# A change to a kernel

A Trainium2 kernel in Tile for eight cores. Each change is traced through the code before it is run; then its result is given, and at the end why.

## The inputs

From the reference program:

~~~python
D_MODEL = 1024
BATCH = 1
SEQ = 2048
DEPTH = 1
D_MIX = D_MODEL
SB_HEADS = 8
SB_HEAD_DIM = 64
SB_WIDTH = SB_HEADS * SB_HEAD_DIM
DF_HEADS = 4
DF_HEAD_DIM = 64
DF_V_DIM = 2 * DF_HEAD_DIM
DF_QK_WIDTH = DF_HEADS * 2 * DF_HEAD_DIM
DF_WIDTH = DF_HEADS * DF_V_DIM
IN_COLS = 4 * SB_WIDTH + 2 * DF_QK_WIDTH + 2 * DF_WIDTH
BLOCK_Q = 128
EPS = 1e-6
kernel_name = "hybrid_stickbreak_diffattn_adaln_block"
_drawn_inputs = setup_float32
def setup_float32(seed: int = 0) -> dict:
    key = jax.random.key(0)
    ks = jax.random.split(key, 16)
    f32 = jnp.float32
    d = D_MODEL
    return {
        "x": jax.random.normal(ks[0], (BATCH, SEQ, d), f32),
        "c": jax.random.normal(ks[1], (BATCH, d), f32),
        "norm_g": 1.0 + 0.02 * jax.random.normal(ks[2], (DEPTH, d), f32),
        "w_ada": 0.5 * d ** -0.5 * jax.random.normal(ks[3], (DEPTH, d, 3 * d), f32),
        "b_ada": 0.01 * jax.random.normal(ks[4], (DEPTH, 3 * d), f32),
        "w_in": d ** -0.5 * jax.random.normal(ks[5], (DEPTH, d, IN_COLS), f32),
        "q_norm_g": 1.0 + 0.02 * jax.random.normal(ks[6], (DEPTH, DF_HEAD_DIM), f32),
        "k_norm_g": 1.0 + 0.02 * jax.random.normal(ks[7], (DEPTH, DF_HEAD_DIM), f32),
        "lambda_q1": 0.1 * jax.random.normal(ks[8], (DEPTH, DF_HEAD_DIM), f32),
        "lambda_k1": 0.1 * jax.random.normal(ks[9], (DEPTH, DF_HEAD_DIM), f32),
        "lambda_q2": 0.1 * jax.random.normal(ks[10], (DEPTH, DF_HEAD_DIM), f32),
        "lambda_k2": 0.1 * jax.random.normal(ks[11], (DEPTH, DF_HEAD_DIM), f32),
        "subln_g": 1.0 + 0.02 * jax.random.normal(ks[12], (DEPTH, DF_V_DIM), f32),
        "w_out": D_MIX ** -0.5 * jax.random.normal(ks[13], (DEPTH, D_MIX, d), f32),
    }
def setup_float32(seed=0):
    import zlib
    import numpy as np
    out = dict(_drawn_inputs(seed))
    spreads = {}
    factors = {'norm_g': 6.337,
     'b_ada': 6.082,
     'q_norm_g': 8.0,
     'k_norm_g': 8.0,
     'lambda_q1': 5.718,
     'lambda_k1': 64.0,
     'lambda_q2': 64.0,
     'subln_g': 36.298,
     'lambda_k2': 8.0}
    for name, (base, spread) in spreads.items():
        noise = np.random.default_rng([zlib.crc32(name.encode()), seed]).standard_normal(out[name].shape)
        drawn = base * np.exp(spread * noise) if base else spread * noise
        out[name] = __import__('jax').numpy.asarray(drawn.astype(out[name].dtype))
    for name, factor in factors.items():
        out[name] = (out[name] * factor).astype(out[name].dtype)
    return out
def setup_inputs():
    return {k: jnp.asarray(v).astype(jnp.bfloat16) for k, v in setup_float32(0).items()}
~~~

## The kernel

This version passes the check below.

~~~python
import math
import ml_dtypes
import numpy as np
import concourse.bass as bass
from concourse import mybir
from concourse.libnrt import TRN2_NUM_CORES_PER_NODE, PhysicalAddress, get_dma_mask_from_physical, logical_to_physical_core_id
AF = mybir.ActivationFunctionType
OP = mybir.AluOpType
AX = mybir.AxisListType
BF = mybir.dt.bfloat16
FH = mybir.dt.float16
F32 = mybir.dt.float32
ALL = ("core_a", "core_b", "hbm")
GROUPS = [list(range(8))]
NEG = -1.0e30
EPS = 1e-6
LAM_INIT = 0.8 - 0.6 * math.exp(0.0)
NW = 576
C_SQ, C_SK, C_DQ, C_DK, C_SV, C_SG, C_DG, C_DV = 0, 64, 128, 192, 256, 320, 384, 448
def input_shard_spec():
    return {"w_ada": (None, None, ALL), "b_ada": (None, ALL)}
def _tables():
    i = np.arange(128)
    r, c = i[:, None], i[None, :]
    ident = (r == c).astype(np.float32)
    m_ge = np.where(r >= c, NEG, 0.0)
    m_gt = np.where(r > c, NEG, 0.0)
    m_lt = np.where(c > r, NEG, 0.0)
    bft = np.stack([ident, m_ge, m_gt, m_lt, -m_ge], 1).astype(ml_dtypes.bfloat16)
    tri = (r >= c).astype(np.float32)
    dmat = (r == c - 1).astype(np.float32) - ident
    edge = ((r == 127) & (c == 0)).astype(np.float32)
    shift = (r == c - 1).astype(np.float32)
    ones = np.ones((128, 128), np.float32)
    fht = np.stack([ident, tri, 0.5 * dmat, 0.5 * edge, 0.5 * shift, ones], 1).astype(np.float16)
    s = np.arange(2048)
    slope = np.stack([(2.0 ** (-2.0 * (core // 2 + 1))) * s for core in range(8)]).astype(np.float16)
    parity = np.array([[1.0 - core % 2, core % 2] for core in range(8)], np.float32)
    return bft, fht, slope, parity
def kernel(tc, ins, outs):
    nc = tc.nc
    out = outs[0]
    x, w_in, w_out, w_ada = ins["x"], ins["w_in"], ins["w_out"], ins["w_ada"]
    bft_np, fht_np, slope_np, par_np = _tables()
    bft_d = nc.inline_tensor(bft_np, name="tab_bf")
    fht_d = nc.inline_tensor(fht_np, name="tab_fh")
    slope_d = nc.inline_tensor(slope_np, name="tab_slope")
    par_d = nc.inline_tensor(par_np, name="tab_par")
    mm = nc.tensor.matmul
    ET = mybir.EngineType
    with (
        tc.sbuf_pool(name="const", bufs=1) as cp,
        tc.sbuf_pool(name="work", bufs=2) as wp,
        tc.sbuf_pool(name="work4", bufs=4) as wp4,
        tc.sbuf_pool(name="works", bufs=10) as wps,
        tc.psum_pool(name="big", bufs=6) as pb,
        tc.psum_pool(name="acc", bufs=1) as pa,
        tc.manual_schedule(engines={ET.Activation, ET.PE, ET.DVE, ET.Pool}),
    ):
        pid = nc.sync.partition_id()
        pid2, pidm = pid // 2, pid % 2
        def big(dtype=F32, shape=(128, 512)):
            return pb.tile(list(shape), dtype, tag="big", name="big")
        pre = tc.sbuf_pool(name="pre", bufs=1)
        pp = pre.__enter__()
        bft = cp.tile([128, 5, 128], BF, name="bft")
        fht = cp.tile([128, 6, 128], FH, name="fht")
        xo = pp.tile([128, 2, 1024], BF, name="xo")
        wa = pp.tile([128, 8, 384], BF, name="wa")
        W = pp.tile([128, 8, NW], BF, name="W")
        cT = cp.tile([128, 8], BF, name="cT")
        ba = cp.tile([128, 3], BF, name="ba")
        ng = cp.tile([128, 8], BF, name="ng")
        w3 = w_in[0, :, :].rearrange("(k p) c -> p k c", p=128)
        def load_x(h, eng, p):
            for c in (2 * h, 2 * h + 1):
                eng.dma_start(out=xo[(c % 2) * 64 : (c % 2) * 64 + 64, h, :], in_=x[0, bass.ds(p * 64 + c * 512, 64), :])
        load_x(0, nc.sync, pid)
        nc.sync.dma_start(out=wa[:], in_=w_ada[0, :, :].rearrange("(k p) c -> p k c", p=128))
        nc.scalar.dma_start(out=cT[:], in_=ins["c"][0, :].rearrange("(k p) -> p k", p=128), allow_slow_non_contiguous=True)
        nc.scalar.dma_start(out=ba[:], in_=ins["b_ada"][0, :].rearrange("(k p) -> p k", p=128), allow_slow_non_contiguous=True)
        nc.scalar.dma_start(out=fht[:, 0, :], in_=fht_d[:, 0, :])
        for c0, src in ((C_SQ, 0), (C_SK, 512), (C_DQ, 2048), (C_DK, 2560)):
            nc.sync.dma_start(out=W[:, :, c0 : c0 + 64], in_=w3[:, :, bass.ds(pid * 64 + src, 64)])
        nc.sync.dma_start(out=ng[:], in_=ins["norm_g"][0, :].rearrange("(k p) -> p k", p=128), allow_slow_non_contiguous=True)
        apid = nc.scalar.partition_id()
        apid2, apidm = apid // 2, apid % 2
        def second_loads():
            load_x(1, nc.scalar, apid)
            for c0, width, src in ((C_SV, 64, apid * 64 + 1024), (C_SG, 64, apid * 64 + 1536), (C_DV, 128, apid2 * 128 + 3072), (C_DG, 64, apid * 64 + 3584)):
                nc.scalar.dma_start(out=W[:, :, c0 : c0 + width], in_=w3[:, :, bass.ds(src, width)])
            nc.scalar.dma_start(out=fht[:, 1:6, :], in_=fht_d[:, 1:6, :])
            nc.scalar.dma_start(out=bft[:], in_=bft_d[:])
        QA = cp.tile([128, 2048], FH, name="QA")
        KA = cp.tile([128, 2048], FH, name="KA")
        qT = cp.tile([128, 2048], FH, name="qT")
        kT = cp.tile([128, 2048], FH, name="kT")
        phalf = cp.tile([128, 8], F32, name="phalf")
        nc.vector.memset(phalf[:], -0.5)
        warm = cp.tile([128, 1], F32, name="warm")
        nc.scalar.activation(warm[:], phalf[:, 0:1], AF.Square)
        gq = cp.tile([64, 2], BF, name="gq")
        nc.sync.dma_start(out=gq[:, 0:1], in_=ins["q_norm_g"][0, :].unsqueeze(1))
        nc.sync.dma_start(out=gq[:, 1:2], in_=ins["k_norm_g"][0, :].unsqueeze(1))
        lamv = cp.tile([128, 4, 64], BF, name="lamv")
        for i, n in enumerate(("lambda_q1", "lambda_k1", "lambda_q2", "lambda_k2")):
            nc.sync.dma_start(out=lamv[:, i, :], in_=ins[n][0:1, :].broadcast_to([128, 64]))
        for t in (KA, QA, qT, kT):
            nc.vector.memset(t[64:128, :], 0.0)
        nc.gpsimd.memset(KA[96:97, :], 1.0)
        nc.gpsimd.memset(QA[64:65, :], 1.0)
        Y = cp.tile([128, 16, 584], FH, name="Y")
        nc.vector.memset(Y[:, :, NW : NW + 8], 1.0)
        onf = cp.tile([128, 128], F32, name="onf")
        nc.vector.memset(onf[:], 1.0)
        nc.sync.dma_start(out=KA[64:65, :], in_=slope_d[bass.ds(pid, 1), :])
        subg = cp.tile([128, 64], BF, name="subg")
        nc.sync.dma_start(out=subg[:], in_=ins["subln_g"][0:1, bass.ds(pidm * 64, 64)].broadcast_to([128, 64]))
        par = cp.tile([128, 2], F32, name="par")
        nc.sync.dma_start(out=par[:], in_=par_d[bass.ds(pid, 1), :].broadcast_to([128, 2]))
        ident, m_ge, m_gt, m_lt, p_ge = (bft[:, i, :] for i in range(5))
        identh, tri, dmat, edge, shift, ones = (fht[:, i, :] for i in range(6))
        small = cp.tile([128, 3], F32, name="small")
        pm = big()
        for j in range(3):
            for k in range(8):
                mm(pm[:, j : j + 1], wa[:, k, j * 128 : (j + 1) * 128], cT[:, k : k + 1], start=k == 0, stop=k == 7)
        ss = cp.tile([128, 2], F32, name="ss")
        rr = cp.tile([128, 2], F32, name="rr")
        xs = pp.tile([128, 2, 1024], FH, name="xs")
        xTo = pp.tile([128, 4, 8, 64], FH, name="xTo")
        xT = [cp.tile([128, 8, 8, 64], FH, name=f"xT{c}") for c in range(4)]
        alls = cp.tile([128, 8, 3], F32, name="alls")
        def prep(h):
            sq = pp.tile([128, 1024], BF, name=f"sqx{h}")
            nc.scalar.activation(sq[:], xo[:, h, :], AF.Square, accum_out=ss[:, h : h + 1])
            nc.vector.tensor_scalar(ss[:, h : h + 1], ss[:, h : h + 1], 1.0 / 1024, EPS, OP.mult, OP.add)
            nc.gpsimd.tensor_tensor(rr[:, h : h + 1], ss[:, h : h + 1], phalf[:, 0:1], OP.pow)
            nc.vector.tensor_scalar_mul(xs[:, h, :], xo[:, h, :], rr[:, h : h + 1])
        def prep_t(h):
            tp = big(FH, (128, 8, 128))
            for k in range(8):
                nc.tensor.transpose(tp[:, k, :], xs[:, h, k * 128 : (k + 1) * 128], identh)
            tv = tp[:].rearrange("p k (t s) -> p t k s", t=2)
            nc.vector.tensor_copy(xTo[:, 2 * h, :, :], tv[:, 0, :, :])
            nc.scalar.copy(xTo[:, 2 * h + 1, :, :], tv[:, 1, :, :])
        nc.vector.tensor_tensor(small[:], pm[:, 0:3], ba[:], OP.add)
        prep(0)
        prep_t(0)
        mod = cp.tile([128, 24], F32, name="mod")
        A = cp.tile([128, 8], F32, name="A")
        shb = pp.tile([128, 8, 128], FH, name="shb")
        Wp = cp.tile([128, 8, NW], FH, name="Wp")
        bias = cp.tile([128, NW], F32, name="bias")
        accn = [0]
        def acc_bank():
            accn[0] += 1
            return pa.tile([128, 512], F32, name="accA" if accn[0] % 2 else "accB")
        QK, VG = (0, 256), (256, NW)
        def proj(b, part, fill=()):
            a, e = part
            c, i = b // 4, b % 4
            ps = acc_bank()
            fill = list(fill)
            for k in range(8):
                lt = xT[c][:, k, 2 * i : 2 * i + 2, :].rearrange("p r s -> p (r s)")
                mm(ps[:, 0 : e - a], lt, Wp[:, k, a:e], start=k == 0, stop=k == 7)
                if k % 2 and fill:
                    fill.pop(0)()
            nc.vector.tensor_tensor(Y[:, b, a:e], ps[:, 0 : e - a], bias[:, a:e], OP.add)
            for u in fill:
                u()
        def fold(part, groups):
            a, e = part
            pbias = big()
            for c0, width in groups:
                for k in range(8):
                    mm(pbias[:, c0 - a : c0 - a + width], shb[:, k, :], W[:, k, c0 : c0 + width], start=k == 0, stop=k == 7)
            for k in range(8):
                nc.vector.tensor_scalar_mul(Wp[:, k, a:e], W[:, k, a:e], A[:, k : k + 1])
            (nc.vector.tensor_copy if part == QK else nc.scalar.copy)(bias[:, a:e], pbias[:, 0 : e - a])
        ns, yns = {}, {}
        gqk = cp.tile([64, 1], F32, name="gqk")
        def norms_a(c, hf):
            yq = Y[:, 4 * c + 2 * hf : 4 * c + 2 * hf + 2, C_DQ : C_DQ + 128]
            if hf == 0:
                ns[c] = wp.tile([128, 8], F32, name="s2n")
            sq = wp.tile([128, 2, 128], F32, name="sqn")
            nc.vector.tensor_tensor(sq[:], yq, yq, OP.mult)
            s1 = wp.tile([128, 4], F32, name="s1n")
            nc.vector.tensor_reduce(s1[:], sq[:].rearrange("p b (j d) -> p (b j) d", j=2), AX.X, OP.add)
            nc.vector.tensor_scalar(s1[:], s1[:], 1.0 / 64, EPS, OP.mult, OP.add)
            nc.gpsimd.tensor_tensor(ns[c][:, 4 * hf : 4 * hf + 4], s1[:], phalf[:, 0:4], OP.pow)
        def norms_b(c):
            bs = slice(4 * c, 4 * c + 4)
            yn = yns[c] = wp.tile([128, 4, 2, 64], FH, name="yn")
            nc.vector.tensor_tensor(
                yn[:], Y[:, bs, C_DQ : C_DQ + 128].rearrange("p b (j d) -> p b j d", j=2),
                ns[c][:].rearrange("p (b j) -> p b j", j=2).unsqueeze(3).broadcast_to([128, 4, 2, 64]), OP.mult,
            )
        def transposes(c):
            q0 = c * 512
            yn = yns[c]
            tp = big(FH, (128, 8, 128))
            for i in range(4):
                nc.tensor.transpose(tp[:, 4 + i, :], Y[:, 4 * c + i, C_SQ : C_SQ + 128], identh)
            for i in range(4):
                nc.tensor.transpose(tp[:, i, :], yn[:, i, :, :].rearrange("p j d -> p (j d)"), identh)
            tpf = tp[:].rearrange("p a s -> p (a s)")
            nc.scalar.mul(qT[0:64, q0 : q0 + 512], tpf[0:64, 512:1024], 0.125)
            nc.scalar.copy(kT[0:64, q0 : q0 + 512], tpf[64:128, 512:1024])
            nc.vector.tensor_scalar_mul(QA[0:64, q0 : q0 + 512], tpf[0:64, 0:512], gqk[:])
            nc.vector.tensor_copy(KA[0:64, q0 : q0 + 512], tpf[64:128, 0:512])
        with tc.collective(replica_groups=GROUPS, shared_outs=[alls[:]] + [t[:] for t in xT], sems=5) as cc:
            def gather(c):
                cc.remote_dma_broadcast_einops(xT[c][:], xTo[:, c, :, :], remote_sem=cc.sems[c], repeat="R p k s -> S p k R s")
            cc.remote_dma_broadcast_einops(alls[:], small[:], remote_sem=cc.sems[4], repeat="R p f -> S p R f")
            gather(0)
            cc.wait_inc(cc.sems[4], 16, acquire=[alls[:]])
            gather(1)
            second_loads()
            nc.vector.tensor_copy(mod[:].rearrange("p (r j) -> p r j", j=3), alls[:])
            nc.vector.tensor_scalar_add(A[:], mod[:, 8:16], 1.0)
            nc.vector.tensor_tensor(A[:], A[:], ng[:], OP.mult)
            nc.vector.tensor_copy(shb[:], mod[:, 0:8].unsqueeze(2).broadcast_to([128, 8, 128]))
            fold(QK, ((C_SQ, 64), (C_SK, 64), (C_DQ, 64), (C_DK, 64)))
            cc.wait_inc(cc.sems[0], 16, acquire=[xT[0][:]])
            cc.wait_inc(cc.sems[1], 16, acquire=[xT[1][:]])
            proj(0, QK)
            proj(1, QK)
            norms_a(0, 0)
            proj(2, QK)
            prep(1)
            proj(3, QK)
            norms_a(0, 1)
            proj(4, QK)
            proj(5, QK)
            fold(VG, ((C_SV, 64), (C_SG, 64), (C_DV, 128), (C_DG, 64)))
            norms_b(0)
            prep_t(1)
            gather(2)
            gather(3)
            norms_a(1, 0)
            nc.vector.scalar_tensor_tensor(gqk[:], gq[:, 0:1], 0.125, gq[:, 1:2], OP.mult, OP.mult)
            proj(6, QK)
            transposes(0)
            proj(7, QK)
            norms_a(1, 1)
            cc.wait_inc(cc.sems[2], 16, acquire=[xT[2][:]])
            cc.wait_inc(cc.sems[3], 16, acquire=[xT[3][:]])
        lp = cp.tile([128, 2, 64], F32, name="lp")
        nc.vector.tensor_tensor(lp[:], lamv[:, 0::2, :], lamv[:, 1::2, :], OP.mult)
        ls = cp.tile([128, 2], F32, name="ls")
        nc.vector.tensor_reduce(ls[:], lp[:], AX.X, OP.add)
        nc.vector.tensor_scalar_min(ls[:], ls[:], 88.0)
        le, lam, nlam, kap, fac, epsk, thr = (cp.tile([128, 2 - (n > 0)], F32, name=f"dc{n}") for n in range(7))
        def head_constants():
            nc.scalar.activation(le[:], ls[:], AF.Exp)
            v = nc.vector
            return [
                lambda: v.scalar_tensor_tensor(lam[:], le[:, 0:1], LAM_INIT, le[:, 1:2], OP.add, OP.subtract),
                lambda: v.tensor_scalar_mul(nlam[:], lam[:], -1.0),
                lambda: v.tensor_tensor(kap[:], lam[:], nlam[:], OP.max),
                lambda: v.tensor_scalar_max(kap[:], kap[:], 1.0),
                lambda: v.reciprocal(kap[:], kap[:]),
                lambda: v.scalar_tensor_tensor(fac[:], nlam[:], par[:, 1:2], par[:, 0:1], OP.mult, OP.add),
                lambda: v.tensor_tensor(fac[:], fac[:], kap[:], OP.mult),
                lambda: v.tensor_scalar(epsk[:], kap[:], kap[:], EPS, OP.mult, OP.mult),
                lambda: v.tensor_scalar_mul(thr[:], kap[:], 2.0**60),
                lambda: v.tensor_scalar_max(epsk[:], epsk[:], 1.0e-30),
                lambda: v.tensor_scalar(thr[:], thr[:], thr[:], 2.0, OP.mult, OP.mult),
            ]
        pre.__exit__(None, None, None)
        late = tc.sbuf_pool(name="late", bufs=1, reuse_waits="tile")
        lp_ = late.__enter__()
        wr = lp_.tile([128, 8, 512], BF, name="wr")
        xr = cp.tile([128, 4, 512], BF, name="xr")
        def late_loads():
            nc.scalar.dma_start(out=wr[:], in_=w_out[0, :, :].rearrange("(k p) c -> p k c", p=128)[:, :, bass.ds(apidm * 512, 512)])
            for c in range(4):
                nc.scalar.dma_start(out=xr[:, c, :], in_=x[0, bass.ds(apid2 * 128 + c * 512, 128), bass.ds(apidm * 512, 512)])
        dv = cp.tile([128, 16, 64], FH, name="dv")
        Gs = [cp.tile([128, 4, 128], FH, name=f"Gs{i}") for i in range(2)]
        send = [lp_.tile([128, 4, 2, 256], FH, name=f"send{i}") for i in range(2)]
        send_f = send[1][:].rearrange("p j t f -> p (j t f)")
        send_d = send_f[:, 0:1536].rearrange("p (j t f) -> p j t f", t=2, f=192)
        send_s = send_f[:, 1536:2048].rearrange("p (j t f) -> p j t f", t=2, f=64)
        sps = [cp.tile([128, 1280 + 2048 * c], FH, name=f"sp{c}") for c in range(4)]
        recv = [xT[2 + c // 2][:, 4 * (c % 2) : 4 * (c % 2) + 4, :, :].rearrange("p a k s -> p (a k s)").rearrange("p (r f) -> p r f", f=256) for c in range(4)]
        recv_f = recv[3].rearrange("p r f -> p (r f)")
        recv_d = recv_f[:, 0:1536].rearrange("p (r f) -> p r f", f=192)
        recv_s = recv_f[:, 1536:2048].rearrange("p (r f) -> p r f", f=64)
        full = [xT[c % 2][:].rearrange("p r k s -> p r (k s)").bitcast(BF) for c in range(4)]
        def sp_view(c, i):
            f = max(0, i - 4 * c)
            base = i * 512 if f == 0 else 4 * c * 512 + sum(512 - 128 * g for g in range(f))
            return sps[c][:, base : base + 512 - 128 * f], f
        def vdiff(c):
            pd = big()
            for i in range(4):
                b = 4 * c + i
                o = pd[:, i * 64 : i * 64 + 64]
                mm(o, dmat, Y[:, b, C_SV : C_SV + 64], start=True, stop=b == 0)
                if b > 0:
                    mm(o, edge, Y[:, b - 1, C_SV : C_SV + 64], start=False, stop=True)
            nc.scalar.copy(dv[:, 4 * c : 4 * c + 4, :], pd[:, 0:256].rearrange("p (b d) -> p b d", d=64))
        def scores(c, i, lhs, rhs, kk, mask):
            f = max(0, i - 4 * c)
            ps = big()
            diag = i >= 4 * c
            mm(ps[:, 128 * f : 512], lhs[0:kk, i * 128 : i * 128 + 128], rhs[0:kk, c * 512 + 128 * f : c * 512 + 512], start=True, stop=not diag)
            if diag:
                mm(ps[:, 128 * f : 128 * f + 128], ident, mask, start=False, stop=True)
            return ps, f
        def sp_unit(c, i):
            ps, f = scores(c, i, kT, qT, 128, m_ge)
            nc.scalar.activation(sp_view(c, i)[0], ps[:, 128 * f : 512], AF.Softplus)
        def max_units(c):
            mx = wp.tile([128, 4, 4], F32, name="mx")
            units = []
            def unit(i, t):
                b = 4 * c + i
                nk = (b + 1) * 128
                s0 = t * 512
                w = min(512, nk - s0)
                last = s0 + w == nk
                ps = big()
                mm(ps[:, 0:w], QA[0:96, b * 128 : b * 128 + 128], KA[0:96, s0 : s0 + w], start=True, stop=not last)
                if last:
                    mm(ps[:, w - 128 : w], ident, m_lt, start=False, stop=True)
                nc.vector.tensor_reduce(mx[:, i, t : t + 1], ps[:, 0:w], AX.X, OP.max)
            negm = wp.tile([128, 4], FH, name="negm")
            def fin_a():
                m1 = wp.tile([128, 4], F32, name="m1")
                nc.vector.tensor_reduce(m1[:], mx[:, :, 0 : c + 1], AX.X, OP.max)
                nc.vector.tensor_scalar_mul(negm[:], m1[:], -1.0)
            def fin_b():
                pr = big()
                for i in range(4):
                    mm(pr[:, i * 128 : i * 128 + 128], negm[:, i : i + 1].broadcast_to([128, 128]), identh, start=True, stop=True)
                nc.vector.tensor_copy(QA[96:97, c * 512 : c * 512 + 512], pr[96:97, :])
            for i in range(4):
                for t in range(c + 1):
                    units.append(lambda i=i, t=t: unit(i, t))
            return units, fin_a, fin_b
        def fill_units(c):
            sp = [lambda i=i: sp_unit(c, i) for i in range(4 * c + 3, -1, -1)]
            mxu, fin_a, fin_b = max_units(c)
            units = []
            for a, b in zip(sp, mxu):
                units += [a, b]
            assert len(sp) == len(mxu)
            units.append(lambda: (fin_a(), after(1, fin_b)))
            return units
        subs = cp.tile([128, 64], F32, name="subs")
        nc.vector.tensor_scalar_mul(subs[:], subg[:], 0.5 * (1.0 - LAM_INIT))
        Wo = lp_.tile([128, 8, 512], FH, name="Wo")
        dg = lp_.tile([128, 4, 128], F32, name="dg")
        gb = lp_.tile([128, 512], F32, name="gb")
        def gate_a():
            gsel = cp.tile([128, 4], F32, name="gsel")
            nc.vector.tensor_scalar_mul(gsel[:], mod[:, 16:20], par[:, 0:1])
            nc.vector.scalar_tensor_tensor(gsel[:], mod[:, 20:24], par[:, 1:2], gsel[:], OP.mult, OP.add)
            for k in range(4):
                nc.vector.tensor_scalar_mul(dg[:, k, :], ident, gsel[:, k : k + 1])
        def gate_b():
            pg = big()
            for k in range(4):
                mm(pg[:, k * 128 : k * 128 + 128], onf[:], dg[:, k, :], start=True, stop=True)
            nc.scalar.copy(gb[:], pg[:])
        def gate_c():
            for k in range(8):
                nc.gpsimd.tensor_tensor(Wo[:, k, :], wr[:, k, :], gb[:], OP.mult)
        def run(n):
            for u in queue[:n]:
                u()
            del queue[:n]
        sums = {}
        def sum_unit(c, i):
            if i == 0:
                return
            spv, f = sp_view(c, i)
            Sn = wps.tile([128, 512], FH, name="S")
            eng = nc.gpsimd if c < 2 else nc.vector
            if i == 4 * c + 3:
                eng.tensor_copy(Sn[:, 128 * f : 512], spv)
            else:
                So, sf = sums[c, i + 1]
                eng.tensor_tensor(Sn[:, 128 * sf : 512], So[:, 128 * sf : 512], spv[:, 128 * (sf - f) :], OP.add)
                if sf > f:
                    eng.tensor_copy(Sn[:, 128 * f : 128 * sf], spv[:, 0 : 128 * (sf - f)])
            sums[c, i] = (Sn, f)
        queue, deferred = [], []
        def step(b, part, n=0):
            proj(b, part, queue[:n])
            del queue[:n]
            for wait, u in list(deferred):
                if wait == 0:
                    u()
            deferred[:] = [(wait - 1, u) for wait, u in deferred if wait]
        def after(n, fn, *args):
            deferred.append((n, lambda: fn(*args)))
        def ready(c):
            transposes(c)
            after(0, lambda: queue.extend(fill_units(c)))
        queue.extend(fill_units(0))
        step(0, VG)
        norms_b(1)
        step(1, VG, 3)
        step(2, VG, 3)
        ready(1)
        step(3, VG, 3)
        after(0, vdiff, 0)
        late_loads()
        step(4, VG)
        gate_a()
        for b in (5, 6, 7):
            step(b, VG, 3)
        after(0, vdiff, 1)
        step(8, QK, 1)
        gate_b()
        step(9, QK, 1)
        norms_a(2, 0)
        step(10, QK, 1)
        step(11, QK, 1)
        norms_a(2, 1)
        step(8, VG, 2)
        step(9, VG, 2)
        norms_b(2)
        step(10, VG)
        ready(2)
        step(11, VG)
        gate_c()
        after(0, vdiff, 2)
        step(12, QK, 3)
        step(13, QK, 3)
        norms_a(3, 0)
        step(14, QK, 3)
        step(15, QK, 3)
        norms_a(3, 1)
        for u in [(c, i) for c in range(2) for i in range(4 * c + 3, -1, -1)]:
            sum_unit(*u)
        run(8)
        norms_b(3)
        run(4)
        transposes(3)
        step(12, VG)
        old = list(queue)
        rest = []
        mxu, fin_a, fin_b = max_units(3)
        for n in range(16):
            rest.append(lambda n=n: sp_unit(3, 15 - n))
            if n > 5 and n != 9:
                rest.append(mxu.pop(0))
        step(13, VG, len(old))
        queue.extend(rest)
        step(14, VG, 4)
        step(15, VG, 4)
        for n, u in enumerate(queue):
            u()
            if n == 3:
                vdiff(3)
        queue.clear()
        for _, u in deferred:
            u()
        mxu += [fin_a, lambda: None, fin_b]
        def gates(c):
            bs = slice(4 * c, 4 * c + 4)
            e = wp.tile([128, 4, 128], F32, name="e", bufs=1)
            nc.scalar.activation(e[:], Y[:, bs, C_SG : C_SG + 128], AF.Tanh, scale=0.5)
            nc.vector.scalar_tensor_tensor(Gs[c % 2][:], e[:], 1.0, Y[:, bs, C_SG : C_SG + 128], OP.add, OP.mult)
            dst = send_d[:, :, :, 128:192] if c == 3 else send[c % 2][:, :, :, 192:256]
            nc.vector.tensor_tensor(
                dst, Gs[c % 2][:, :, 64:128].unsqueeze(2).broadcast_to([128, 4, 2, 64]),
                subs[:].unsqueeze(1).unsqueeze(1).broadcast_to([128, 4, 2, 64]), OP.mult,
            )
        def stage_a(kind, c, i):
            if kind == "d":
                psd, f = scores(c, i, KA, QA, 97, m_gt)
                P = wp4.tile([128, 512], FH, name="P")
                nc.scalar.activation(P[:, 128 * f : 512], psd[:, 128 * f : 512], AF.Exp)
                return P, f
            spv, f = sp_view(c, i)
            first = i == 4 * c + 3
            pc = big()
            diag = i >= 4 * c
            mm(pc[:, 128 * f : 512], tri, spv, start=True, stop=first and not diag)
            if not first:
                So, sf = sums[c, i + 1]
                mm(pc[:, 128 * sf : 512], ones, So[:, 128 * sf : 512], start=False, stop=not diag)
            if diag:
                mm(pc[:, 128 * f : 128 * f + 128], ident, p_ge, start=False, stop=True)
            Wt = wp4.tile([128, 512], FH, name="Wt")
            nc.scalar.activation(Wt[:, 128 * f : 512], pc[:, 128 * f : 512], AF.Exp, scale=-1.0)
            return Wt, f
        accs = {}
        def stage_b(kind, c, i, res):
            P, f = res
            if kind == "d" and i == 4 * c + 3:
                accs["A"] = pa.tile([128, 512], F32, name="accA")
                accs["B"] = pa.tile([128, 512], F32, name="accB")
                accs["sA"] = accs["sB"] = False
            accA, accB = accs["A"], accs["B"]
            def acc_mm(bank, o, lhsT, rhs):
                st = not accs["s" + bank]
                accs["s" + bank] = True
                mm(o, lhsT, rhs, start=st, stop=False, skip_group_check=True)
            if kind == "d":
                for j in range(f, 4):
                    o = accB[:, j * 129 : j * 129 + 129] if j < 3 else accA[:, 256:385]
                    acc_mm("B" if j < 3 else "A", o, P[:, j * 128 : j * 128 + 128], Y[:, i, C_DV : C_DV + 129])
                return
            if i == 4 * c + 3:
                for j in range(4):
                    b = 4 * c + j
                    acc_mm("A", accA[:, j * 64 : j * 64 + 64], shift, Y[:, b, C_SV : C_SV + 64])
                    if b > 0:
                        acc_mm("A", accA[:, j * 64 : j * 64 + 64], edge, Y[:, b - 1, C_SV : C_SV + 64])
            for j in range(f, 4):
                acc_mm("A", accA[:, j * 64 : j * 64 + 64], P[:, j * 128 : j * 128 + 128], dv[:, i, :])
        def exchange(rv, sd):
            with tc.collective(replica_groups=GROUPS, shared_outs=[rv], sems=1) as cc:
                inc = cc.remote_dma_broadcast_einops(rv, sd.rearrange("p j t f -> p (j t) f"), remote_sem=cc.sems[0], rearrange="R p S f -> S p R f")
                cc.wait_inc(cc.sems[0], inc, acquire=[rv])
        def finalize_d(c, dst, aA, aB):
            rs = wp.tile([128, 4], F32, name="rs")
            nc.vector.reciprocal(rs[:, 0:3], aB.rearrange("p (b d) -> p b d", d=129)[:, :, 128])
            nc.vector.reciprocal(rs[:, 3:4], aA[:, 128:129])
            nc.vector.tensor_scalar_mul(rs[:], rs[:], fac[:])
            for j in range(4):
                src = (aB[:, j * 129 : j * 129 + 128] if j < 3 else aA[:, 0:128]).unsqueeze(1).broadcast_to([128, 2, 128])
                if c < 3 and j < 2:
                    nc.scalar.mul(dst[:, j, :, :], src, rs[:, j : j + 1])
                else:
                    nc.vector.tensor_scalar_mul(dst[:, j, :, :], src, rs[:, j : j + 1])
        def finalize_s(c, dst, aA):
            nc.vector.tensor_tensor(
                dst, aA.rearrange("p (b d) -> p b d", d=64).unsqueeze(2).broadcast_to([128, 4, 2, 64]),
                Gs[c % 2][:, :, 0:64].unsqueeze(2).broadcast_to([128, 4, 2, 64]), OP.mult,
            )
        def finalize(c):
            sd = send[c % 2]
            aS = wp.tile([128, 772], F32, name="aS", bufs=1)
            nc.vector.tensor_copy(aS[:, 0:385], accs["A"][:, 0:385])
            nc.scalar.copy(aS[:, 385:772], accs["B"][:, 0:387])
            finalize_d(c, sd[:, :, :, 64:192], aS[:, 256:385], aS[:, 385:772])
            finalize_s(c, sd[:, :, :, 0:64], aS[:, 0:256])
            exchange(recv[c], sd[:])
        final = []
        def final_cc():
            if not final:
                halves = [full[3].rearrange("p r (h f) -> p h r f", h=2)[:, h] for h in range(2)]
                bufs = [recv_d, recv_s, full[2]] + halves
                ctx = tc.collective(replica_groups=GROUPS, shared_outs=bufs, sems=5)
                final.extend((ctx, ctx.__enter__(), halves))
            return final[1]
        def last_exchange(rv, sd, sem):
            cc = final_cc()
            inc = cc.remote_dma_broadcast_einops(rv, sd.rearrange("p j t f -> p (j t) f"), remote_sem=cc.sems[sem], rearrange="R p S f -> S p R f")
            cc.wait_inc(cc.sems[sem], inc, acquire=[rv])
        def last_d():
            aS = wp.tile([128, 772], F32, name="aS", bufs=1)
            nc.vector.tensor_copy(aS[:, 256:385], accs["A"][:, 256:385])
            finalize_d(3, send_d[:, :, :, 0:128], aS[:, 256:385], accs["B"][:, 0:387])
            last_exchange(recv_d, send_d, 0)
        def last_s():
            finalize_s(3, send_s, accs["A"][:, 0:256])
            last_exchange(recv_s, send_s, 1)
        fins = [{} for _ in range(4)]
        def finish_norm(c):
            fin = fins[c]
            if c == 3:
                ro = recv_d.rearrange("p (h j) f -> p h j f", j=2)
                rg = ro[:, :, :, 128:192]
            else:
                rv = recv[c].rearrange("p (h j) f -> p h j f", j=2)
                ro, rg = rv[:, :, :, 64:192], rv[:, :, :, 192:256]
                sbm = fin["sbm"] = wp.tile([128, 8, 64], FH, name="sbm", bufs=1)
                nc.vector.tensor_copy(sbm[:], recv[c][:, :, 0:64])
            o = wp.tile([128, 4, 128], F32, name="o", bufs=1)
            nc.vector.tensor_tensor(o[:], ro[:, :, 0, 0:128], ro[:, :, 1, 0:128], OP.add)
            sq = wp.tile([128, 4, 128], F32, name="sq", bufs=1)
            s1 = wp.tile([128, 4], F32, name="s1")
            for i in range(4):
                if c == 3:
                    nc.vector.scalar_tensor_tensor(sq[:, i, :], o[:, i, :], 1.0 / 128, o[:, i, :], OP.mult, OP.mult, accum_out=s1[:, i : i + 1])
                else:
                    nc.scalar.activation(sq[:, i, :], o[:, i, :], AF.Square, scale=128.0**-0.5, accum_out=s1[:, i : i + 1])
            fin["x"] = (o, s1, rg)
        def finish_norm2(c):
            fin = fins[c]
            o, s1, rg = fin["x"]
            s2 = wp.tile([128, 4], F32, name="s2")
            nc.vector.tensor_scalar_add(s2[:], s1[:], epsk[:])
            s3 = wp.tile([128, 4], F32, name="s3")
            nc.gpsimd.tensor_tensor(s3[:], s2[:], phalf[:, 0:4], OP.pow)
            fin["y"] = (o, s1, s3, rg)
        def finish_mix(c):
            fin = fins[c]
            o, s1, s3, rg = fin["y"]
            nc.vector.scalar_tensor_tensor(s3[:], s1[:], thr[:], s3[:], OP.is_lt, OP.mult)
            mix = wp.tile([128, 4, 128], BF, name="mix", bufs=1)
            for i in range(4):
                nc.vector.scalar_tensor_tensor(
                    mix[:, i, :].rearrange("p (j d) -> p j d", j=2), o[:, i, :].rearrange("p (j d) -> p j d", j=2),
                    s3[:, i : i + 1], rg[:, i, :, :], OP.mult, OP.mult,
                )
            fin["mix"] = mix
        def finish_sb(c):
            fin = fins[c]
            tp = big(FH, (128, 4, 128))
            for i in range(4):
                sb = recv_s if c == 3 else fin["sbm"]
                nc.tensor.transpose(tp[:, i, :], sb[:, 2 * i : 2 * i + 2, :].rearrange("p j d -> p (j d)"), identh)
            mixT = wp.tile([128, 4, 128], FH, name="mixT", bufs=1)
            (nc.scalar.copy if c == 3 else nc.vector.tensor_copy)(mixT[:], tp[:])
            fin["T"] = mixT
        def finish_df(c):
            fin = fins[c]
            mix = fin["mix"]
            tpb = big(BF, (128, 4, 128))
            for i in range(4):
                nc.tensor.transpose(tpb[:, i, :], mix[:, i, :], ident)
            mixTb = wp.tile([128, 4, 128], BF, name="mixTb", bufs=1)
            nc.vector.tensor_copy(mixTb[:], tpb[:])
            fin["Tb"] = mixTb
        def out_sb(c):
            fin = fins[c]
            if c < 3:
                fin["po"] = big()
            for k in range(4):
                mm(fin["po"][:], fin["T"][:, k, :], Wo[:, k, :], start=k == 0, stop=False)
        def out_df(c):
            fin = fins[c]
            if c == 3:
                fin["po"] = pa.tile([128, 512], F32, name="accB")
            for k in range(4):
                mm(fin["po"][:], fin["Tb"][:, k, :], Wo[:, k + 4, :], start=c == 3 and k == 0, stop=k == 3)
            if c == 3:
                xd = fin["xd"] = wp.tile([128, 512], F32, name="xd", bufs=1)
                nc.vector.tensor_tensor(xd[:], fin["po"][:], xr[:, c, :], OP.add)
        node = TRN2_NUM_CORES_PER_NODE
        def route(arm):
            first = arm.logical % node - arm.logical % 8
            phys = [logical_to_physical_core_id(first + r, arm.node_id_4, trn_type="TRN2") for r in range(8)]
            masks = [get_dma_mask_from_physical(p, phys[0]) for p in phys]
            return arm.logical % 8, PhysicalAddress.from_phys(phys[0]), masks
        def to_rank0(pieces):
            cc = final_cc()
            sems = cc.sems[3:5]
            for arm in tc.SwitchCoreId([ET.Pool], n=4 * node):
                rank, pa, masks = route(arm)
                for (d, src), sem in zip(pieces, sems):
                    cc.remote_dma(d[:, rank, :], src, remote_sem=sem, pid=pa.pnc, routing_id=pa.rid, dma_engine_mask=masks[rank])
                for (d, _), sem in zip(pieces, sems):
                    if rank == 0:
                        cc.wait_inc(sem, sum(m.bit_count() for m in masks), acquire=[d])
            final[0].__exit__(None, None, None)
        def last_out():
            fin = fins[3]
            halves = []
            for h in range(2):
                cs = slice(h * 256, h * 256 + 256)
                po = big()
                for k in range(4):
                    mm(po[:, 0:256], fin["T"][:, k, :], Wo[:, k, cs], start=k == 0, stop=k == 3)
                res = wp.tile([128, 256], BF, name="resh")
                nc.vector.tensor_tensor(res[:], po[:, 0:256], fin["xd"][:, cs], OP.add)
                halves.append((final[2][h], res[:]))
            to_rank0(halves)
            for h, (d, _) in enumerate(halves):
                for t, eng in enumerate((nc.sync, nc.scalar)):
                    c0 = t * 512 + h * 256
                    eng.dma_start(
                        out=out[0, 3 * 512 : 4 * 512, c0 : c0 + 256].rearrange("(j p) f -> p j f", p=128),
                        in_=d.rearrange("p (j t) f -> p j t f", t=2)[:, :, t, :],
                    )
        def finish_out(c):
            fin = fins[c]
            po = fin["po"]
            res = wp.tile([128, 512], BF, name="res")
            nc.vector.tensor_tensor(res[:], po[:], xr[:, c, :], OP.add)
            fl = full[c]
            if c == 2:
                cc = final_cc()
                inc = cc.remote_dma_broadcast_einops(fl, res[:], remote_sem=cc.sems[2], repeat="R p f -> S p R f")
                fin["wait"] = lambda: cc.wait_inc(cc.sems[2], inc, acquire=[fl])
                return
            with tc.collective(replica_groups=GROUPS, shared_outs=[fl], sems=1) as cc:
                inc = cc.remote_dma_broadcast_einops(fl, res[:], remote_sem=cc.sems[0], repeat="R p f -> S p R f")
                cc.wait_inc(cc.sems[0], inc, acquire=[fl])
            write(c)
        def write(c):
            fl = full[c]
            nc.sync.dma_start(
                out=out[0, c * 512 : c * 512 + 512, :].rearrange("(j p) m -> p j m", p=128),
                in_=fl.rearrange("p (j t) f -> p j (t f)", t=2),
            )
        order = [(k, c, i) for c in range(3) for i in range(4 * c + 3, -1, -1) for k in "ds"]
        order += [(k, 3, i) for k in "ds" for i in range(15, -1, -1)]
        s_units = [(c, i) for k, c, i in order if k == "s"]
        LA, LS = 4, 5
        pend, later = {}, {}
        next_sum = 12
        consts = head_constants()
        def at(m, fn, *args):
            later.setdefault(m, []).append(lambda: fn(*args))
        for n in range(len(order) + LA):
            if n < len(order):
                k, c, i = order[n]
                if k == "s":
                    want = s_units.index((c, i)) + LS
                    while next_sum <= min(want, len(s_units) - 1):
                        sum_unit(*s_units[next_sum])
                        next_sum += 1
                if mxu and n >= 12 and n % 3 == 0:
                    mxu.pop(0)()
                pend[n] = stage_a(k, c, i)
                for fn in consts[:2]:
                    fn()
                del consts[:2]
                if k == "d" and i == (10 if c == 3 else 4 * c + 1):
                    gates(c)
            m = n - LA
            if m >= 0:
                k, c, i = order[m]
                stage_b(k, c, i, pend.pop(m))
                if c < 3 and i == 0 and k == "s":
                    finalize(c)
                    d = (22, 16, 8)[c]
                    steps = (0, 2, 3, 6, 7, 9, 11, 12)
                    fns = (finish_norm, finish_norm2, finish_sb, finish_mix, out_sb, finish_df, out_df, finish_out)
                    for t, fn in zip(steps, fns):
                        at(m + d + t, fn, c)
                if c == 3 and i == 0 and k == "d":
                    last_d()
                    for t, fn in ((6, finish_norm), (6, finish_norm2), (8, finish_mix)):
                        at(m + t, fn, 3)
                for fn in later.pop(m, []):
                    fn()
        last_s()
        fins[2]["wait"]()
        write(2)
        for m in sorted(later):
            for fn in later[m]:
                fn()
        finish_df(3)
        out_df(3)
        idle = big()
        for k in range(8):
            mm(idle[:], identh, Wo[:, k, :], start=True, stop=True)
        finish_sb(3)
        last_out()
        late.__exit__(None, None, None)
~~~

## The check

Each version is built for the chip and then run in the instruction-level simulator with its race detector on. The run must end, and the outputs must be finite and agree with the reference within bounds. A version can fail by a data race, a semaphore race, a deadlock, NaN or inf, wrong values, a read of memory that it has not written, or a refusal by the build. The simulator fills memory that was never written with NaN and refuses most reads of bytes that still belong to an earlier tile. Tile gives a tile its slot at its first write; tiles of one tag take their slots in the order in which the code first writes them, while other ready work may be reordered; a deadlock over slots is found when the kernel is built.

## Change 1, to the kernel above

~~~diff
--- before.py
+++ after.py
@@ -52,7 +52,7 @@
         tc.sbuf_pool(name="const", bufs=1) as cp,
         tc.sbuf_pool(name="work", bufs=2) as wp,
         tc.sbuf_pool(name="work4", bufs=4) as wp4,
-        tc.sbuf_pool(name="works", bufs=10) as wps,
+        tc.sbuf_pool(name="works", bufs=19) as wps,
         tc.psum_pool(name="big", bufs=6) as pb,
         tc.psum_pool(name="acc", bufs=1) as pa,
         tc.manual_schedule(engines={ET.Activation, ET.PE, ET.DVE, ET.Pool}),
@@ -136,6 +136,7 @@
             nc.scalar.activation(sq[:], xo[:, h, :], AF.Square, accum_out=ss[:, h : h + 1])
             nc.vector.tensor_scalar(ss[:, h : h + 1], ss[:, h : h + 1], 1.0 / 1024, EPS, OP.mult, OP.add)
             nc.gpsimd.tensor_tensor(rr[:, h : h + 1], ss[:, h : h + 1], phalf[:, 0:1], OP.pow)
+        def prep_x(h):
             nc.vector.tensor_scalar_mul(xs[:, h, :], xo[:, h, :], rr[:, h : h + 1])
         def prep_t(h):
             tp = big(FH, (128, 8, 128))
@@ -146,6 +147,7 @@
             nc.scalar.copy(xTo[:, 2 * h + 1, :, :], tv[:, 1, :, :])
         nc.vector.tensor_tensor(small[:], pm[:, 0:3], ba[:], OP.add)
         prep(0)
+        prep_x(0)
         prep_t(0)
         mod = cp.tile([128, 24], F32, name="mod")
         A = cp.tile([128, 8], F32, name="A")
@@ -235,6 +237,7 @@
             norms_a(0, 1)
             proj(4, QK)
             proj(5, QK)
+            prep_x(1)
             fold(VG, ((C_SV, 64), (C_SG, 64), (C_DV, 128), (C_DG, 64)))
             norms_b(0)
             prep_t(1)
@@ -381,7 +384,7 @@
                 return
             spv, f = sp_view(c, i)
             Sn = wps.tile([128, 512], FH, name="S")
-            eng = nc.gpsimd if c < 2 else nc.vector
+            eng = nc.gpsimd if c < 3 else nc.vector
             if i == 4 * c + 3:
                 eng.tensor_copy(Sn[:, 128 * f : 512], spv)
             else:
@@ -438,7 +441,7 @@
         step(14, QK, 3)
         step(15, QK, 3)
         norms_a(3, 1)
-        for u in [(c, i) for c in range(2) for i in range(4 * c + 3, -1, -1)]:
+        for u in [(c, i) for c in range(3) for i in range(4 * c + 3, -1, -1)]:
             sum_unit(*u)
         run(8)
         norms_b(3)
@@ -450,7 +453,7 @@
         mxu, fin_a, fin_b = max_units(3)
         for n in range(16):
             rest.append(lambda n=n: sp_unit(3, 15 - n))
-            if n > 5 and n != 9:
+            if n > 2:
                 rest.append(mxu.pop(0))
         step(13, VG, len(old))
         queue.extend(rest)
@@ -470,7 +473,7 @@
             nc.scalar.activation(e[:], Y[:, bs, C_SG : C_SG + 128], AF.Tanh, scale=0.5)
             nc.vector.scalar_tensor_tensor(Gs[c % 2][:], e[:], 1.0, Y[:, bs, C_SG : C_SG + 128], OP.add, OP.mult)
             dst = send_d[:, :, :, 128:192] if c == 3 else send[c % 2][:, :, :, 192:256]
-            nc.vector.tensor_tensor(
+            nc.gpsimd.tensor_tensor(
                 dst, Gs[c % 2][:, :, 64:128].unsqueeze(2).broadcast_to([128, 4, 2, 64]),
                 subs[:].unsqueeze(1).unsqueeze(1).broadcast_to([128, 4, 2, 64]), OP.mult,
             )
@@ -529,12 +532,9 @@
             nc.vector.tensor_scalar_mul(rs[:], rs[:], fac[:])
             for j in range(4):
                 src = (aB[:, j * 129 : j * 129 + 128] if j < 3 else aA[:, 0:128]).unsqueeze(1).broadcast_to([128, 2, 128])
-                if c < 3 and j < 2:
-                    nc.scalar.mul(dst[:, j, :, :], src, rs[:, j : j + 1])
-                else:
-                    nc.vector.tensor_scalar_mul(dst[:, j, :, :], src, rs[:, j : j + 1])
+                nc.vector.tensor_scalar_mul(dst[:, j, :, :], src, rs[:, j : j + 1])
         def finalize_s(c, dst, aA):
-            nc.vector.tensor_tensor(
+            (nc.gpsimd if c < 2 else nc.vector).tensor_tensor(
                 dst, aA.rearrange("p (b d) -> p b d", d=64).unsqueeze(2).broadcast_to([128, 4, 2, 64]),
                 Gs[c % 2][:, :, 0:64].unsqueeze(2).broadcast_to([128, 4, 2, 64]), OP.mult,
             )
@@ -578,14 +578,11 @@
                 sbm = fin["sbm"] = wp.tile([128, 8, 64], FH, name="sbm", bufs=1)
                 nc.vector.tensor_copy(sbm[:], recv[c][:, :, 0:64])
             o = wp.tile([128, 4, 128], F32, name="o", bufs=1)
-            nc.vector.tensor_tensor(o[:], ro[:, :, 0, 0:128], ro[:, :, 1, 0:128], OP.add)
+            (nc.gpsimd if c < 2 else nc.vector).tensor_tensor(o[:], ro[:, :, 0, 0:128], ro[:, :, 1, 0:128], OP.add)
             sq = wp.tile([128, 4, 128], F32, name="sq", bufs=1)
             s1 = wp.tile([128, 4], F32, name="s1")
             for i in range(4):
-                if c == 3:
-                    nc.vector.scalar_tensor_tensor(sq[:, i, :], o[:, i, :], 1.0 / 128, o[:, i, :], OP.mult, OP.mult, accum_out=s1[:, i : i + 1])
-                else:
-                    nc.scalar.activation(sq[:, i, :], o[:, i, :], AF.Square, scale=128.0**-0.5, accum_out=s1[:, i : i + 1])
+                nc.vector.scalar_tensor_tensor(sq[:, i, :], o[:, i, :], 1.0 / 128, o[:, i, :], OP.mult, OP.mult, accum_out=s1[:, i : i + 1])
             fin["x"] = (o, s1, rg)
         def finish_norm2(c):
             fin = fins[c]
@@ -613,7 +610,11 @@
                 sb = recv_s if c == 3 else fin["sbm"]
                 nc.tensor.transpose(tp[:, i, :], sb[:, 2 * i : 2 * i + 2, :].rearrange("p j d -> p (j d)"), identh)
             mixT = wp.tile([128, 4, 128], FH, name="mixT", bufs=1)
-            (nc.scalar.copy if c == 3 else nc.vector.tensor_copy)(mixT[:], tp[:])
+            if c == 3:
+                nc.vector.tensor_copy(mixT[:, 0:2, :], tp[:, 0:2, :])
+                nc.scalar.copy(mixT[:, 2:4, :], tp[:, 2:4, :])
+            else:
+                nc.vector.tensor_copy(mixT[:], tp[:])
             fin["T"] = mixT
         def finish_df(c):
             fin = fins[c]
@@ -701,7 +702,7 @@
         s_units = [(c, i) for k, c, i in order if k == "s"]
         LA, LS = 4, 5
         pend, later = {}, {}
-        next_sum = 12
+        next_sum = 24
         consts = head_constants()
         def at(m, fn, *args):
             later.setdefault(m, []).append(lambda: fn(*args))
@@ -728,7 +729,7 @@
                 if c < 3 and i == 0 and k == "s":
                     finalize(c)
                     d = (22, 16, 8)[c]
-                    steps = (0, 2, 3, 6, 7, 9, 11, 12)
+                    steps = (0, 3, 4, 7, 7, 9, 11, 12) if c < 2 else (0, 1, 3, 4, 6, 7, 9, 10)
                     fns = (finish_norm, finish_norm2, finish_sb, finish_mix, out_sb, finish_df, out_df, finish_out)
                     for t, fn in zip(steps, fns):
                         at(m + d + t, fn, c)
@@ -747,7 +748,7 @@
         finish_df(3)
         out_df(3)
         idle = big()
-        for k in range(8):
+        for k in range(5):
             mm(idle[:], identh, Wo[:, k, :], start=True, stop=True)
         finish_sb(3)
         last_out()
~~~

### Trace

1. The hunks, in order.
 - `works` goes from 10 to 19 slots of tag `S`, 1024 bytes each.
 - `prep` is split; `prep_x(h)` writes `xs` from `rr`. It is called after `prep(0)` and, for h=1, after `proj(5, QK)`.
 - `sum_unit` uses gpsimd for c < 3.
 - The early sum loop covers `range(3)`.
 - The fill of the last steps pops `mxu` for n > 2.
 - `gates` multiplies on gpsimd into `send`/`send_d`.
 - `finalize_d` uses DVE only; `finalize_s` uses gpsimd for c < 2.
 - `finish_norm`: `o` on gpsimd for c < 2, squares on DVE.
 - `finish_sb(3)` splits the copy of `tp` between DVE and ACT.
 - `next_sum` becomes 24; `steps` change; the `idle` loop has 5 trips.

2. Does SBUF still hold? Small tiles are rounded up to 32 bytes.
 - const: tables 1280+1536; QA, KA, qT, kT 16384; Y 18688; onf 512; xT 32768; Wp 9216; bias 2304; xr 4096; dv 2048; Gs 2048; sps 2560+6656+10752+14848 = 34816; lamv 512; lp 512; subs 256; subg 128; small tiles 864. Sum 127968.
 - work: sqn 2048, yn 2048, resh 1024, res 2048, e 2048, aS 3104, sbm 1024, o 2048, sq 2048, mix, mixT and mixTb 3072, xd 2048, small ones 640. Sum 23200.
 - work4 is 8192; works is 19 × 1024 = 19456.
 - The larger of the two scoped pools is pre: xo 4096, wa 6144, W 9216, sqx 4096, xs 4096, xTo 4096, shb 2048 = 33792. late is 28672.
 - Total 212608. The Trainium skill's SBUF page gives about 208 KiB usable, 212992 bytes. It fits narrowly.

3. Is `xs[:, 1]` written before `prep_t(1)` reads it? `prep(1)` writes `rr[:, 1:2]` after `proj(2, QK)`, `prep_x(1)` follows `proj(5, QK)`, and `prep_t(1)` comes after `norms_b(0)`. `xo` and `xs` stay live until `pre.__exit__`. Closed.

4. Slots of `S`: c=0 makes tiles for i=3..1 (3), c=1 for 7..1 (7), c=2 for 11..1 (11), 21 in all against 19 slots. Do tiles 20 and 21 close a cycle?
 - Tile 20 is (2,2) and takes the slot of (0,3). The last reader of (0,3) is `mm(pc[:, 128 * sf : 512], ones, So...)` in stage_a("s",0,2), at n=3.
 - Tile 21 is (2,1) and waits for (0,2), read in stage_a("s",0,1) at n=5.
 - Pool stalls there. PE up to n=5 needs sums (0,3) and (0,2), which Pool wrote first, and work of ACT and DVE. Between the loop and n=5, `norms_b(3)` needs a Pool `pow`, issued in `norms_a(3, 1)` before the loop. The Pool product of `gates(0)` at n=4 is read only by the exchange.
 - No instruction before n=5 on PE, ACT or DVE needs a later Pool result. No cycle.

5. The early loop now also runs `sum_unit(2, 11..1)`. Who has written `sp_view(2, i)` at that point? The units in `queue` are counted.
 - `fill_units(0)` has 4+4+1 = 9 units; steps 1, 2 and 3 VG take 3 each, leaving 0.
 - `ready(1)` is called before `step(3, VG, 3)`, so its deferred extend adds 8+8+1 = 17 at the end of that step. Steps 5, 6, 7 take 9, steps 8 to 11 QK take 4, steps 8 and 9 VG take 4. That leaves 0.
 - `ready(2)` precedes `step(11, VG)`, whose deferred call adds 12+12+1 = 25.
 - `step(12, QK, 3)` to `step(15, QK, 3)` take 12.
 - The list alternates by `units += [a, b]`, so the 12 taken hold six `sp_unit` calls: `range(4 * c + 3, -1, -1)` gives i = 11, 10, 9, 8, 7, 6.
 - 13 units remain when the sum loop is reached. `run(8)` follows it and holds `sp_unit(2, 5)` to `sp_unit(2, 2)`; `run(4)` holds i = 1 and 0.
 The cross-check is exact: 12+8+4 = 24, leaving the `fin_a` unit for `old`.

6. So what does `sum_unit(2, 5)` read? First trip (2,11): `eng.tensor_copy(Sn[:, 128 * f : 512], spv)`, f=3, written. Middle trip (2,6): f=0, base 6·512 = 3072, columns 3072..3583, written by `sp_unit(2, 6)`. Next trip (2,5): columns 5·512 = 2560..3071 of `sps[2]`.
 - The only writer of `sps[2]` is `nc.scalar.activation(sp_view(c, i)[0], ...)` in `sp_unit`. For i=5 that call comes after the loop, in `run(8)`.
 - Could another i cover those columns? For i ≤ 8 the base is i·512 with length 512; i = 9, 10, 11 start at 4608, 4992 and 5248. All are disjoint.
 - Could Tile order the read after that write? Dependencies follow the order in which accesses are traced. The read is traced first, so the later Softplus is a write after read and waits for Pool, not the reverse.
 - Could an earlier tile leave bytes there? `sps` lies in the `const` pool with one slot per name, and the code gives those bytes to nothing else.
 The read therefore hits never-written memory on every schedule. The same holds for (2,4) to (2,1): columns 2048..2559 down to 512..1023. In the version before, the loop stopped at c=1, whose `sp_unit` calls had all run, and c=2 sums began in the main loop after `run(4)`.

7. How far does it spread? `S` of (2,5) goes into `mm(pc..., ones, So...)` for (2,4) and on to (2,0), then into `Wt` and the output of chunk 2. If the read itself were not stopped, NaN would follow.

8. The remaining places.
 - gpsimd operands: `gates` reads `Gs` and `subs`; `finalize_s` for c < 2 gets `aS[:, 0:256]`, an SBUF copy; `o` reads `recv`. None is PSUM, which the Trainium skill's PSUM page forbids to GpSimd. For c=3 `accs["A"]` is PSUM, but that call stays on DVE.
 - `finalize_d` at c=3 reads PSUM on DVE, with one tensor input.
 - `finish_sb(3)`: the two copies cover `tp[:, 0:4]`. Both engines read one PSUM bank; Tile serializes same-bank pairs of two engines within a tile.
 - `rest` pops 13 of the 16 `mxu` units, leaving 3 plus `fin_a`, a no-op and `fin_b`: 6 pops at n = 12, 15, ..., 27, well before c=3 needs row 96 of `QA`.
 - `steps` keep each stage in list order within a chunk; equal times (7, 7) append `finish_mix` and `out_sb` in order.
 - `next_sum = 24`: index 24 is (3,15), matching the 24 units of c < 3.
 - The `idle` result is never read.

9. Weighing: the space is tight but fits, the slot wait resolves, and the engine moves are legal. The one fault is certain: Pool's add for (2,5) reads columns 2560..3071 of `sps[2]` before any instruction has written them. It comes before the main loop, ahead of anything that could be seen in an output. The forecast is failure by a read of unwritten memory, with NaN as its consequence if the simulator reports it later.

Verdict before the run: it reads memory that it has not written, or goes out of bounds (chance of passing: 3 in 100).

### Result

The version deadlocked.

~~~text
concourse.bass_interp.DeadlockException: Deadlock detected!
Tile S_1019 (needed by I-1020, InstTensorTensor from kernel.py::392) is waiting for a slot of tag 'S' (without tag= or offset=, a tile's tag is its name) of pool 'works' (bufs=19); all of that tag's slots are held by S_1000, S_1003, S_1006, S_1009, S_1011, S_1013, S_1015, S_1017, S_973, S_975, S_978, S_981, S_983, S_986, S_989, S_992, S_994, S_996, S_998.
Tile accA_1101 (needed by I-1102, InstMatmult from kernel.py::169) is waiting for a slot of tag 'accA' (without tag= or offset=, a tile's tag is its name) of pool 'acc' (bufs=1); all of that tag's slots are held by accA_1076.
If the tiles on a line above must be live at the same time, raise bufs= for their tag or give some of them another tag.
Core 0, ins I-1022, InstTensorTensor from kernel.py::392 deadlocked waiting for instruction I-1020, InstTensorTensor from kernel.py::392 to complete in instruction I-1022
Core 0, ins I-1044, InstActivation from kernel.py::320 deadlocked waiting for instruction I-1020, InstTensorTensor from kernel.py::392 to complete in instruction I-1044
Core 0, ins I-1052, InstActivation from kernel.py::320 deadlocked waiting for instruction I-1022, InstTensorTensor from kernel.py::392 to complete in instruction I-1052
Core 0, ins I-1052, InstActivation from kernel.py::320 deadlocked waiting for instruction I-1044, InstActivation from kernel.py::320 to start in instruction I-1052
Core 0, ins I-1058, InstActivation from kernel.py::320 deadlocked waiting for instruction I-1052, InstActivation from kernel.py::320 to start in instruction I-1058
Core 0, ins I-1072, InstActivation from kernel.py::212 deadlocked waiting for instruction I-1058, InstActivation from kernel.py::320 to start in instruction I-1072
Core 0, ins I-1073, InstTensorCopy from kernel.py::213 deadlocked waiting for instruction I-1072, InstActivation from kernel.py::212 to start in instruction I-1073
[cut]
~~~

## Trying a fix

The message says that I-1020 waits for an `S` slot while all 19 are held. Counting 3, 7 and 11 tiles for c = 0, 1, 2, S_1019 is tile 20, the sum (2,2). It needs the slot of (0,3), whose last reader is the `ones` matmul at n=3. Step 4 overlooked what step 6 found: the early `range(3)` loop reads `sps[2]` before its later Softplus calls. So I-1044, by count `sp_unit(2, 2)`, waits for I-1020. ACT stops, then `transposes(3)` and I-1073 on DVE, likely also the bias add that frees accA_1076. PE cannot pass accA_1101 to reach n=3, which closes the cycle. The repair must trace c=2 sums after their Softplus calls; more slots would leave the unwritten reads. After `run(4)` is the first place.

~~~diff
--- before.py
+++ after.py
@@ -442,9 +442,11 @@
         step(15, QK, 3)
         norms_a(3, 1)
-        for u in [(c, i) for c in range(3) for i in range(4 * c + 3, -1, -1)]:
+        for u in [(c, i) for c in range(2) for i in range(4 * c + 3, -1, -1)]:
             sum_unit(*u)
         run(8)
         norms_b(3)
         run(4)
+        for i in range(11, -1, -1):
+            sum_unit(2, i)
         transposes(3)
         step(12, VG)
~~~

After `run(8)` and `run(4)` all twelve `sp_unit(2, i)` are traced, so every sum reads written columns and no Softplus waits for Pool. Tiles 20 and 21 still wait for n=3 and n=5, but ACT, DVE and PE reach those without a later Pool result. `next_sum = 24` stays right. Left over are the other engine moves. Chance of passing: 84 in 100.

The patched version passed the check.

The pass confirms that the deadlock is gone with the c = 2 sums behind their Softplus calls; the patched version was not run on a chip. The patch cures the fault. All of change 1 stays, gpsimd sums and `next_sum = 24` included, except that the c = 2 sums are now traced behind `run(4)`. Neither `run(8)`, `norms_b(3)` nor `run(4)` issues anything on Pool, so (2,11) to (2,6) still wait only for their own inputs. Tiles 20 and 21 may still wait for their slots. One detail of the try is wrong: I-1073 is not on DVE. The message puts it at line 213, directly after the `nc.scalar.mul` of line 212, so it is `nc.scalar.copy(kT[0:64, ...` on ACT. DVE stands behind it because its next copies in `transposes(3)` read the same PSUM bank of `tp`; the printed part of the message does not show that link.

## Why change 1 failed

The rule, from the code and the message together: a slot is freed only after the last access to its tile, here its last reader, and a read traced before the write of its bytes holds that write back. Here the sum (2,2) waited for the `ones` matmul at n=3, while `sp_unit(2, 2)` waited for that sum. `manual_schedule` keeps each listed engine in code order, so ACT stood at that Softplus with `transposes(3)` behind it. The bias add that frees accA_1076 then stood behind ACT's copies, which is inferred, and PE stood at accA_1101, ahead of the `ones` matmul. Code order alone does not close the cycle: the patched version keeps it and passes.

The kernel before looped over `range(2)`: 10 tiles for 10 slots, and `sps[0]` and `sps[1]` had already been issued.

On a chip. The build stops while the instructions are being ordered, so no program exists and nothing reaches a chip.

The trace in hindsight. Step 4 went wrong. It counted 21 tiles against 19 and named (2,2) and (0,3) correctly, then closed with "No instruction before n=5 on PE, ACT or DVE needs a later Pool result." It looked only for consumers of Pool's outputs. Step 6 supplied the missing edge, "the later Softplus is a write after read and waits for Pool", but step 4 was never reopened with it. Step 9 repeated "the slot wait resolves".

Steps 5 and 6 counted the queue correctly and found a real fault, the reads of `sps[2]` before their writers. No run showed its symptom as an unwritten read, because ordering stopped first. Step 6's "on every schedule" is right about the order of read and write, but no schedule of that version was completed.

Step 9 was wrong to call it "The one fault" and to forecast failure by an unwritten read, since the deadlock over slots is met first. The patched version still asks for 21 tiles in 19 slots and passes: with the c = 2 sums after `run(4)`, no Softplus of `sps[2]` waits for them, so step 4's reasoning then holds. The space total of 212608 bytes recounts correctly.

To carry over. When slot-limited tiles are written earlier in a kernel whose engines keep code order, count the tiles against the slots, and for each write that must wait list what waits on it, including later writers of the bytes it reads, up to the last access that frees the slot.
